# A change to a kernel

A Trainium2 kernel in Tile for eight cores. Each change is traced through the code before it is run; then its result is given, and at the end why.

## The inputs

From the reference program:

~~~python
D_MODEL = 1024
BATCH = 1
SEQ = 256
DEPTH = 1
C_CONV = D_MODEL
K_CONV = 31
HEAD_DIM = 64
N_HEADS = D_MODEL // HEAD_DIM
N_KV_HEADS = N_HEADS // 8
GROUP = N_HEADS // N_KV_HEADS
WINDOW = 128
Q_BLOCK = 128
N_EXPERTS = 32
TOP_K = 4
D_FF = D_MODEL
SWIGLU_LIMIT = 7.0
SWIGLU_ALPHA = 1.702
MOE_BLOCK = 128
EPS = 1e-5
N_GLU = 2 * C_CONV
N_Q = N_HEADS * HEAD_DIM
N_KV = N_KV_HEADS * HEAD_DIM
N_GATE = 2 * D_MODEL
N_IN = N_GLU + N_Q + 2 * N_KV + N_GATE
kernel_name = "hybrid_conformer_swa_sink_alibi_moe"
_drawn_inputs = setup_float32
def setup_float32(seed: int = 0) -> dict:
    key = jax.random.key(0)
    ks = jax.random.split(key, 26)
    f = jnp.float32
    nrm = lambda k, shape, s: jax.random.normal(k, shape, f) * s
    D, F, E = D_MODEL, D_FF, N_EXPERTS
    return {
        "x": nrm(ks[0], (BATCH, SEQ, D), 1.0),
        "g_mix": 1.0 + nrm(ks[1], (D,), 0.05),
        "w_in": nrm(ks[2], (D, N_IN), D ** -0.5),
        "b_in": nrm(ks[3], (N_IN,), 0.02),
        "conv_w": nrm(ks[4], (K_CONV, C_CONV), K_CONV ** -0.5),
        "conv_b": nrm(ks[5], (C_CONV,), 0.02),
        "conv_ln_g": 1.0 + nrm(ks[6], (C_CONV,), 0.05),
        "conv_ln_b": nrm(ks[7], (C_CONV,), 0.02),
        "w_conv_out": nrm(ks[8], (C_CONV, D), C_CONV ** -0.5),
        "b_conv_out": nrm(ks[9], (D,), 0.02),
        "attn_sinks": nrm(ks[10], (N_HEADS,), 0.5),
        "w_attn_out": nrm(ks[11], (N_Q, D), N_Q ** -0.5),
        "b_attn_out": nrm(ks[12], (D,), 0.02),
        "w_out": nrm(ks[13], (D, D), D ** -0.5),
        "g_ffn": 1.0 + nrm(ks[14], (D,), 0.05),
        "w_router": nrm(ks[15], (D, E), D ** -0.5),
        "b_router": nrm(ks[16], (E,), 0.01),
        "w_gate": nrm(ks[17], (E, D, F), D ** -0.5),
        "b_gate": nrm(ks[18], (E, F), 0.02),
        "w_up": nrm(ks[19], (E, D, F), D ** -0.5),
        "b_up": nrm(ks[20], (E, F), 0.02),
        "w_down": nrm(ks[21], (E, F, D), F ** -0.5),
        "b_down": nrm(ks[22], (E, D), 0.02),
        "g_final": 1.0 + nrm(ks[23], (D,), 0.05),
    }
def setup_float32(seed=0):
    import zlib
    import numpy as np
    out = dict(_drawn_inputs(seed))
    spreads = {}
    factors = {'conv_ln_b': 3.074, 'b_gate': 6.501, 'b_up': 8.0, 'b_down': 6.139}
    for name, (base, spread) in spreads.items():
        noise = np.random.default_rng([zlib.crc32(name.encode()), seed]).standard_normal(out[name].shape)
        drawn = base * np.exp(spread * noise) if base else spread * noise
        out[name] = __import__('jax').numpy.asarray(drawn.astype(out[name].dtype))
    for name, factor in factors.items():
        out[name] = (out[name] * factor).astype(out[name].dtype)
    return out
def setup_inputs():
    return {k: jnp.asarray(v).astype(jnp.bfloat16) for k, v in setup_float32(0).items()}
~~~

## The kernel

This version passes the check below.

~~~python
from contextlib import ExitStack
from concourse import mybir
import concourse.bass as bass
import numpy as np
BF = mybir.dt.bfloat16
F32 = mybir.dt.float32
ALU = mybir.AluOpType
ACT = mybir.ActivationFunctionType
AX = mybir.AxisListType
ENG = mybir.EngineType
G8 = [list(range(8))]
EIGHT = ("core_a", "core_b", "hbm")
CAP = 64
NBUF = 7
NBUF2 = 3
DEPTH = 4
W2 = (7, 8, 9)
EPS = 1e-5
def input_shard_spec():
    v8 = (EIGHT,)
    return {
        "conv_b": v8, "conv_ln_g": v8, "conv_ln_b": v8, "b_conv_out": v8, "b_attn_out": v8,
        "conv_w": (None, EIGHT),
        "w_conv_out": (None, EIGHT), "w_attn_out": (None, EIGHT), "w_out": (EIGHT, None),
        "w_gate": (EIGHT, None, None), "w_up": (EIGHT, None, None), "w_down": (EIGHT, None, None),
        "b_gate": (EIGHT, None), "b_up": (EIGHT, None), "b_down": (EIGHT, None),
        "attn_sinks": (EIGHT,),
    }
def kernel(tc, ins, outs):
    nc = tc.nc
    V, S, P, T, Y = nc.vector, nc.scalar, nc.gpsimd, nc.tensor, nc.sync
    slopes_np = np.array([[-(2.0 ** (-(i + 1) / 2.0)) for i in range(16)]], dtype=np.float32)
    slopes_d = nc.inline_tensor(slopes_np, name="slopes_d")
    def row(ap):
        return ap.rearrange("(o n) -> o n", o=1)
    with ExitStack() as es:
        sb = es.enter_context(tc.sbuf_pool(name="sb", bufs=1))
        wp = es.enter_context(tc.tile_pool(name="wts", bufs=NBUF))
        pp = es.enter_context(tc.psum_pool(name="ps", bufs=8))
        late = es.enter_context(ExitStack())
        early_cm = tc.sbuf_pool(name="early", bufs=1)
        early = early_cm.__enter__()
        es.enter_context(tc.manual_schedule(engines={ENG.PE, ENG.DVE, ENG.Activation, ENG.Pool, ENG.SP}))
        STAG = dict(xg="ug", rv2="og", fin="hfa", ysb="part", part2="rv", x3="sg0", hfb="OT", ob="OT", rmoj="u10", rmfj="u10",
                    hTf="u11", wrf="sg1", g4="aT1", sli="aT0")
        ETAG = dict(wca="x", junk2="hT", sc="dg", gt="wkk", st="pT", dgr="e6", t0="e1", za="e1", tb="e2", sq="e3", vsb="e3b", w1="e4", w2="e5", qw="e1", kw="e2", gw0="e2", gw1="e5",
                    t1="e1", d_="e4", th="e5", dd="e6", yy="dg", dgv="e2")
        def tl(shape, dt=BF, name=None):
            return sb.tile(shape, dt, name=name, tag=STAG.get(name, name))
        def el(shape, dt=BF, name=None):
            return early.tile(shape, dt, name=name, tag=ETAG.get(name, name))
        def ps(name):
            return pp.tile([128, 512], F32, tag="ps", name=name)
        def psb(name):
            return pp.tile([128, 1024], BF, tag="ps", name=name)
        onf = tl([128, 128], F32, name="onf")
        V.memset(onf[:], 1.0 / 1024.0)
        stg = tl([8, 512], F32, name="stg")
        ug = tl([128, 8, 256], name="ug")
        og = tl([128, 8, 256], name="og")
        rv = tl([128, 8, 256], name="rv")
        hfa = tl([128, 2, 1024], name="hfa")
        Wa = tl([128, 2, 32], F32, name="Wa")
        prev = []
        def paced(out, in_, depth=DEPTH):
            d = Y.dma_start(out=out, in_=in_)
            if depth and len(prev) >= depth:
                tc.add_manual_dep(d.ins, prev[-depth].ins.name, mybir.DependencyInfo(mybir.DependencyClass.Sync, mybir.DependencyReason.DATA), reason="pace")
            prev.append(d)
        x = el([128, 2, 1024], name="x")
        xd = ins["x"][0].rearrange("(t p) d -> p t d", p=128)
        b_in = ins["b_in"]
        rowa = tl([50, 128], name="rowa")
        rowb = tl([44, 128], name="rowb")
        wi = ins["w_in"].rearrange("(k p) n -> p k n", p=128)
        wz = el([128, 8, 6, 128], name="wz")
        wo = el([128, 1024], name="wo")
        for t in range(2):
            Y.dma_start(out=x[:, t, :], in_=xd[:, t, :])
        Y.dma_start(out=rowa[42:50, :], in_=ins["g_mix"].rearrange("(j n) -> j n", j=8))
        Y.dma_start(out=rowa[0:42, :], in_=b_in.rearrange("(j n) -> j n", j=42))
        Y.dma_start(out=rowb[0:31, :], in_=ins["conv_w"][:, :])
        Y.dma_start(out=rowb[31:32, :], in_=row(ins["conv_b"]))
        pid = nc.partition_id()
        c128 = pid * 128
        kv = pid // 4
        for j, off in ((0, 0), (1, 1024)):
            S.dma_start(out=wz[:, :, j, :], in_=wi[:, :, bass.ds(c128 + off, 128)])
        wkk = el([128, 8, 128], name="wkk")
        Y.dma_start(out=wkk[:, :, 0:64], in_=wi[:, :, bass.ds(kv * 64 + 3072, 64)])
        Y.dma_start(out=wz[:, :, 2, :], in_=wi[:, :, bass.ds(c128 + 2048, 128)])
        Y.dma_start(out=wz[:, :, 3, 64:128], in_=wi[:, :, bass.ds(kv * 64 + 3200, 64)])
        for j, off in ((4, 3328), (5, 4352)):
            paced(wz[:, :, j, :], wi[:, :, bass.ds(c128 + off, 128)])
        iop = el([128, 128], F32, name="iop")
        P.iota(iop[:], [[1, 128]], base=0, channel_multiplier=-1, allow_small_or_imprecise_dtypes=True)
        mh = tl([128, 2], F32, name="mh")
        V.memset(mh[:], -0.5)
        wrm = tl([128, 2], F32, name="wrm")
        S.activation(wrm[:], mh[:, 0:2], ACT.Tanh)
        onb = tl([128, 128], name="onb")
        V.memset(onb[:], 1.0)
        idb = tl([128, 128], name="idb")
        V.tensor_scalar(idb[:], iop[:], 0.0, None, ALU.is_equal)
        idf = tl([128, 128], F32, name="idf")
        V.tensor_scalar(idf[:], iop[:], 0.0, None, ALU.is_equal)
        on1 = tl([128, 128], F32, name="on1")
        V.memset(on1[:], 1.0)
        u = el([128, 286], name="u")
        V.memset(u[:, 0:30], 0.0)
        def warm(n):
            p_ = ps("warm")
            for i in range(2 * n):
                T.matmul(p_[:, 0:128], onb[:], onb[:], start=True, stop=True)
        kb = tl([128, 1], name="kb")
        for h in range(2):
            P.dma_start(out=kb[h * 64:(h + 1) * 64, :], in_=b_in[3072:3200].rearrange("(n o) -> n o", o=1)[bass.ds(kv * 64, 64), :])
        slp = tl([128, 2], F32, name="slp")
        P.dma_start(out=slp[:], in_=slopes_d[:, bass.ds(pid * 2, 2)].broadcast_to([128, 2]))
        dst = el([128, 384], F32, name="dst")
        P.iota(dst[:, 0:128], [[-1, 128]], base=0, channel_multiplier=1, allow_small_or_imprecise_dtypes=True)
        P.iota(dst[:, 128:384], [[-1, 256]], base=128, channel_multiplier=1, allow_small_or_imprecise_dtypes=True)
        with tc.collective(replica_groups=G8, shared_outs=[stg[:], ug[:], og[:], rv[:], hfa[:], Wa[:]], sems=9) as cc:
            warm(10)
            ss = tl([128, 2], F32, name="ss")
            junk = el([128, 1024], name="junk2")
            V.scalar_tensor_tensor(junk[:], x[:, 0, :], 1.0, x[:, 0, :], ALU.mult, ALU.mult, accum_out=ss[:, 0:1])
            S.activation(junk[:], x[:, 1, :], ACT.Square, accum_out=ss[:, 1:2])
            pts = [psb(f"hTp{k2}") for k2 in range(4)]
            def xt(t):
                for k in range(8):
                    T.transpose(pts[k // 2][:, (k % 2) * 256 + t * 128: (k % 2) * 256 + (t + 1) * 128], x[:, t, k * 128:(k + 1) * 128], idb[:])
            xt(0)
            pr = psb("pr")
            T.transpose(pr[:, 0:50], rowa[:], idb[0:50, 0:50])
            xt(1)
            cv = tl([128, 50], F32, name="cv")
            V.tensor_copy(cv[:], pr[:, 0:50])
            hT = el([128, 8, 256], name="hT")
            rs = tl([128, 2], F32, name="rs")
            for k2 in range(4):
                if k2 < 2:
                    V.tensor_tensor(hT[:, 2 * k2:2 * k2 + 2, :], pts[k2][:, 0:512].rearrange("p (a b) -> p a b", a=2),
                                    cv[:, 42 + 2 * k2:44 + 2 * k2].unsqueeze(2).broadcast_to([128, 2, 256]), ALU.mult)
                    if k2 == 0:
                        V.tensor_scalar(rs[:], ss[:], 1.0 / 1024.0, EPS, ALU.mult, ALU.add)
                else:
                    for kk in range(2):
                        k = k2 * 2 + kk
                        S.activation(hT[:, k, :], pts[k2][:, kk * 256:(kk + 1) * 256], ACT.Copy, scale=cv[:, 42 + k:43 + k])
            P.tensor_tensor(rs[:], rs[:], mh[:, 0:2], ALU.pow)
            def zmm(j, name):
                p_ = ps(name)
                for k in range(8):
                    T.matmul(p_[:, 0:256], wz[:, k, j, :], hT[:, k, :], start=(k == 0), stop=(k == 7))
                return p_
            prw = psb("prw")
            T.transpose(prw[:, 0:32], rowb[0:32, :], idb[0:32, 0:32])
            cw = tl([128, 32], F32, name="cw")
            V.tensor_scalar(cw[:, 0:31], prw[:, 0:31], 0.5, None, ALU.mult)
            V.tensor_copy(cw[:, 31:32], prw[:, 31:32])
            cb = tl([128, 5], F32, name="cb")
            V.tensor_copy(cb[:, 0:3], cv[:, 0:24].rearrange("p (j e) -> p j e", e=8)[:, :, bass.ds(pid, 1)])
            V.tensor_copy(cb[:, 3:5], cv[:, 26:42].rearrange("p (j e) -> p j e", e=8)[:, :, bass.ds(pid, 1)])
            hb = tl([128, 5], F32, name="hb")
            V.tensor_scalar(hb[:], cb[:], 0.5, None, ALU.mult)
            pa = zmm(0, "pglua")
            dgr = el([128, 2, 128], F32, name="dgr")
            for t in range(2):
                V.tensor_scalar(dgr[:, t, :], idf[:], rs[:, t:t + 1], None, ALU.mult)
            prb = ps("prb")
            T.matmul(prb[:, 0:256], on1[:], dgr[:].rearrange("p a b -> p (a b)"), start=True, stop=True)
            rb = el([128, 256], F32, name="rb")
            pb = zmm(1, "pglub")
            dg = el([128, 31, 128], name="dg")
            def diag(eng, lo, hi):
                for k in range(lo, hi):
                    if eng is S:
                        S.activation(dg[:, k, :], idb[:], ACT.Copy, scale=cw[:, k:k + 1])
                    else:
                        eng.tensor_scalar(dg[:, k, :], idb[:], cw[:, k:k + 1], None, ALU.mult)
            diag(V, 0, 5)
            diag(S, 8, 11)
            diag(P, 14, 20)
            S.copy(rb[:], prb[:, 0:256])
            w1 = el([128, 256], F32, name="w1")
            V.tensor_tensor(w1[:], pa[:, 0:256], rb[:], ALU.mult)
            za = el([128, 256], F32, name="za")
            S.activation(za[:], w1[:], ACT.Identity, bias=cb[:, 0:1])
            w2 = el([128, 256], F32, name="w2")
            V.tensor_tensor(w2[:], pb[:, 0:256], rb[:], ALU.mult)
            tb = el([128, 256], F32, name="tb")
            S.activation(tb[:], w2[:], ACT.Tanh, bias=hb[:, 1:2], scale=0.5)
            diag(V, 5, 8)
            diag(S, 11, 14)
            V.scalar_tensor_tensor(u[:, 30:286], tb[:], 1.0, za[:], ALU.add, ALU.mult)
            diag(V, 20, 31)
            P.tensor_copy(wkk[:, :, 64:128], wkk[:, :, 0:64])
            pc = ps("pconv")
            for k in range(31):
                T.matmul(pc[:, 0:256], dg[:, k, :], u[:, k:k + 256], start=(k == 0), stop=(k == 30))
            P.affine_select(dst[:, 0:128], dst[:, 0:128], [[-1, 128]], ALU.is_ge, 1e30, base=0, channel_multiplier=1)
            P.affine_select(dst[:, 128:384], dst[:, 128:384], [[-1, 256]], ALU.is_ge, 1e30, base=128, channel_multiplier=1)
            P.affine_select(dst[:, 128:384], dst[:, 128:384], [[1, 256]], ALU.is_ge, 1e30, base=-1, channel_multiplier=-1)
            snk = tl([128, 2], name="snk")
            P.dma_start(out=snk[:], in_=row(ins["attn_sinks"]).broadcast_to([128, 2]))
            bv = tl([128, 64], name="bv")
            P.dma_start(out=bv[:], in_=row(b_in[3200:3328])[:, bass.ds(kv * 64, 64)].broadcast_to([128, 64]))
            rowc = tl([12, 128], name="rowc")
            for i, nm in enumerate(("conv_ln_g", "conv_ln_b", "b_conv_out", "b_attn_out")):
                P.dma_start(out=rowc[i:i + 1, :], in_=row(ins[nm]))
            P.dma_start(out=rowc[4:12, :], in_=ins["g_ffn"].rearrange("(j n) -> j n", j=8))
            vsb = el([128, 256], name="vsb")
            V.tensor_scalar(vsb[:], pc[:, 0:256], cw[:, 31:32], None, ALU.add)
            sq = el([128, 256], name="sq")
            S.activation(sq[:], vsb[:], ACT.Square)
            st = el([1, 512], F32, name="st")
            pst = [ps("pstat0"), ps("pstat1")]
            T.matmul(pst[0][0:1, 0:256], onb[:, 0:1], vsb[:], start=True, stop=True)
            T.matmul(pst[1][0:1, 0:256], onb[:, 0:1], sq[:], start=True, stop=True)
            V.tensor_copy(st[:, 0:256], pst[0][0:1, 0:256])
            S.copy(st[:, 256:512], pst[1][0:1, 0:256])
            inc = cc.remote_dma_broadcast_einops(stg[:], st[:], remote_sem=cc.sems[0], repeat="R p f -> S (R p) f")
            cc.wait_inc(cc.sems[0], inc, acquire=[stg[:]])
            wca = el([128, 2, 8, 128], name="wca")
            for i, nm in enumerate(("w_conv_out", "w_attn_out")):
                paced(wca[:, i, :, :], ins[nm].rearrange("(k p) n -> p k n", p=128))
            paced(wo[:], ins["w_out"][:, :])
            pk = ps("pk")
            for k in range(8):
                T.matmul(pk[:, 0:256], wkk[:, k, :], hT[:, k, :], start=(k == 0), stop=(k == 7))
            kbf = tl([128, 1], F32, name="kbf")
            V.tensor_copy(kbf[:], kb[:])
            kw = el([128, 256], F32, name="kw")
            V.tensor_tensor(kw[:], pk[:, 0:256], rb[:], ALU.mult)
            kT = el([128, 256], name="kT")
            V.tensor_scalar(kT[:], kw[:], kbf[:], None, ALU.add)
            pq = zmm(2, "pq")
            qw = el([128, 256], F32, name="qw")
            V.tensor_tensor(qw[:], pq[:, 0:256], rb[:], ALU.mult)
            qT = el([128, 256], name="qT")
            V.tensor_scalar(qT[:], qw[:], cb[:, 2:3], 0.125, ALU.add, ALU.mult)
            pv = ps("pv")
            vv = el([128, 2, 64], name="vv")
            for t in range(2):
                for k in range(8):
                    T.matmul(pv[:, t * 64:(t + 1) * 64], hT[:, k, t * 128:(t + 1) * 128], wz[:, k, 3, 64:128], start=(t + k == 0), stop=(t == 1 and k == 7))
            sc = el([128, 2, 384], F32, name="sc")
            mx = tl([128, 2, 2], F32, name="mx")
            for hd in range(2):
                p_ = ps(f"psc{hd}")
                r = slice(hd * 64, hd * 64 + 64)
                T.matmul(p_[:, 0:128], qT[r, 0:128], kT[r, 0:128], start=True, stop=False)
                T.matmul(p_[:, 128:384], qT[r, 128:256], kT[r, 0:256], start=False, stop=True)
                V.scalar_tensor_tensor(sc[:, hd, :], dst[:], slp[:, hd:hd + 1], p_[:, 0:384], ALU.mult, ALU.add)
            snf = tl([128, 2, 1], F32, name="snf")
            nm_ = tl([128, 2, 2], F32, name="nm_")
            ee = tl([128, 2, 2], F32, name="ee")
            V.tensor_reduce(mx[:, :, 0:1], sc[:, :, 0:128], AX.X, ALU.max)
            V.tensor_copy(snf[:, :, 0], snk[:])
            V.tensor_reduce(mx[:, :, 1:2], sc[:, :, 128:384], AX.X, ALU.max)
            for t in range(2):
                V.scalar_tensor_tensor(vv[:, t, :], pv[:, t * 64:(t + 1) * 64], rs[:, t:t + 1], bv[:], ALU.mult, ALU.add)
            V.tensor_tensor(mx[:], mx[:], snf[:].broadcast_to([128, 2, 2]), ALU.max)
            V.tensor_scalar(nm_[:], mx[:], -1.0, None, ALU.mult)
            V.tensor_tensor(ee[:], nm_[:], snf[:].broadcast_to([128, 2, 2]), ALU.add)
            sm = tl([128, 2, 2], F32, name="sm")
            pe = el([128, 2, 384], name="pe")
            for hd in range(2):
                for n, sl in ((0, slice(0, 128)), (1, slice(128, 384))):
                    S.activation(pe[:, hd, sl], sc[:, hd, sl], ACT.Exp, bias=nm_[:, hd, n:n + 1], accum_out=sm[:, hd, n:n + 1])
            S.activation(ee[:], ee[:], ACT.Exp)
            gt = el([128, 2, 256], F32, name="gt")
            gw = [zmm(4, "pgate0")]
            pm = ps("pmean")
            for t in range(2):
                for i in range(2):
                    T.matmul(pm[:, t * 2 + i:t * 2 + i + 1], stg[:, i * 256 + t * 128:i * 256 + (t + 1) * 128], onf[0:8, 0:1], start=(t + i == 0), stop=(t + i == 2))
            pmb = ps("pmb")
            T.matmul(pmb[:, 0:256], onf[0:8, :], stg[:, 0:256], start=True, stop=True)
            pr2 = psb("pr2")
            T.transpose(pr2[:, 0:12], rowc[:], idb[0:12, 0:12])
            gw.append(zmm(5, "pgate1"))
            va = tl([128, 2], F32, name="va")
            pmv = pm[:, 0:4].rearrange("p (t i) -> p i t", t=2)
            vm = tl([128, 2], F32, name="vm")
            V.tensor_copy(vm[:], pmv[:, 0, :])
            V.tensor_tensor(va[:], vm[:], vm[:], ALU.mult)
            V.scalar_tensor_tensor(va[:], pmv[:, 1, :], EPS, va[:], ALU.add, ALU.subtract)
            P.tensor_tensor(va[:], va[:], mh[:], ALU.pow)
            cl = tl([128, 14], F32, name="cl")
            V.tensor_copy(cl[:, 0:12], pr2[:, 0:12])
            V.tensor_scalar(cl[:, 12:14], pr2[:, 0:2], 0.5, None, ALU.mult)
            t0 = el([128, 256], F32, name="t0")
            V.tensor_scalar(t0[:], pc[:, 0:256], cw[:, 31:32], None, ALU.add)
            V.tensor_tensor(t0[:], t0[:], pmb[:, 0:256], ALU.subtract)
            dgv = el([128, 2, 128], F32, name="dgv")
            for t in range(2):
                V.tensor_scalar(dgv[:, t, :], idf[:], va[:, t:t + 1], None, ALU.mult)
            T.matmul(pmb[:, 256:512], on1[:], dgv[:].rearrange("p a b -> p (a b)"), start=True, stop=True)
            V.tensor_tensor(sm[:], sm[:], ee[:], ALU.add)
            V.reciprocal(sm[:], sm[:])
            for hd in range(2):
                for n, sl in ((0, slice(0, 128)), (1, slice(128, 384))):
                    V.tensor_scalar(pe[:, hd, sl], pe[:, hd, sl], sm[:, hd, n:n + 1], None, ALU.mult)
            d_ = el([128, 256], F32, name="d_")
            V.tensor_tensor(d_[:], t0[:], pmb[:, 256:512], ALU.mult)
            dd = el([128, 256], F32, name="dd")
            V.tensor_scalar(dd[:], d_[:], cl[:, 12:13], cl[:, 13:14], ALU.mult, ALU.add)
            th = el([128, 256], F32, name="th")
            S.activation(th[:], dd[:], ACT.Tanh)
            pT = el([128, 2, 3, 128], name="pT")
            for hd in range(2):
                p_ = psb(f"ppT{hd}")
                for b in range(3):
                    T.transpose(p_[:, b * 128:(b + 1) * 128], pe[:, hd, b * 128:(b + 1) * 128], idb[:])
                pt_ = p_[:, 0:384].rearrange("p (a b) -> p a b", a=3)
                if hd == 0:
                    V.tensor_copy(pT[:, hd, :, :], pt_)
                else:
                    S.copy(pT[:, hd, :, :], pt_)
            uT = el([128, 256], name="uT")
            V.scalar_tensor_tensor(uT[:], th[:], 1.0, dd[:], ALU.add, ALU.mult)
            incu = cc.remote_dma_broadcast_einops(ug[:], uT[:], remote_sem=cc.sems[1], repeat="R p f -> S p R f")
            po = ps("po")
            for hd in range(2):
                r = slice(hd * 64, hd * 64 + 64)
                T.matmul(po[r, 0:128], vv[:, 0, :], pT[:, hd, 0, :], start=True, stop=False)
                T.matmul(po[r, 128:256], vv[:, 0, :], pT[:, hd, 1, :], start=False, stop=False)
                T.matmul(po[r, 128:256], vv[:, 1, :], pT[:, hd, 2, :], start=False, stop=True)
            oT = el([128, 256], name="oT")
            V.tensor_copy(oT[:], po[:, 0:256])
            inco = cc.remote_dma_broadcast_einops(og[:], oT[:], remote_sem=cc.sems[2], repeat="R p f -> S p R f")
            cc.wait_inc(cc.sems[1], incu, acquire=[ug[:]])
            cc.wait_inc(cc.sems[2], inco, acquire=[og[:]])
            for i in range(2):
                g_ = el([128, 256], F32, name=f"gw{i}")
                V.tensor_tensor(g_[:], gw[i][:, 0:256], rb[:], ALU.mult)
                S.activation(gt[:, i, :], g_[:], ACT.Tanh, bias=hb[:, 3 + i:4 + i], scale=0.5)
                S.activation(gt[:, i, :], gt[:, i, :], ACT.Copy, bias=0.5, scale=0.5)
            xo = tl([128, 256], name="xo")
            wr = tl([128, 8, 32], name="wr")
            br = tl([32, 32], name="br")
            g4 = tl([4, 2, 256], name="g4")
            bgu = tl([128, 3, 4, 128], name="bgu")
            V.memset(bgu[:], 0.0)
            for t in range(2):
                P.dma_start(out=xo[t * 64:(t + 1) * 64, :], in_=xd[:, t, :][bass.ds(pid * 16, 16), :].rearrange("p (q f) -> (p q) f", q=4))
            P.dma_start(out=wr[:], in_=ins["w_router"].rearrange("(k p) n -> p k n", p=128))
            P.dma_start(out=br[:], in_=row(ins["b_router"]).broadcast_to([32, 32]))
            for i, nm in enumerate(("g_ffn", "g_final")):
                P.dma_start(out=g4[:, i, :], in_=ins[nm].rearrange("(q f) -> q f", q=4))
            sli = tl([4, 128], F32, name="sli")
            P.iota(sli[:].rearrange("p (a b) -> p a b", b=4), [[0, 32], [1, 4]], base=0, channel_multiplier=-1, allow_small_or_imprecise_dtypes=True)
            blk = tl([128, 128], F32, name="blk")
            P.affine_select(blk[:].rearrange("p (a b) -> p a b", b=4), onf[:].rearrange("p (a b) -> p a b", b=4),
                            [[-4, 32], [0, 4]], ALU.is_ge, 0.0, base=0, channel_multiplier=1)
            P.affine_select(blk[:].rearrange("p (a b) -> p a b", b=4), blk[:].rearrange("p (a b) -> p a b", b=4),
                            [[4, 32], [0, 4]], ALU.is_ge, 0.0, base=3, channel_multiplier=-1)
            wrf = tl([128, 8, 32], F32, name="wrf")
            P.tensor_tensor(wrf[:], wr[:], cl[:, 4:12].unsqueeze(2).broadcast_to([128, 8, 32]), ALU.mult)
            brf = tl([32, 32], F32, name="brf")
            P.tensor_copy(brf[:], br[:])
            io64 = tl([128, CAP], F32, name="io64")
            P.iota(io64[:], [[1, CAP]], base=1, channel_multiplier=0, allow_small_or_imprecise_dtypes=True)
            upt = tl([128, 128], name="upt")
            V.tensor_scalar(upt[:], iop[:], 0.0, None, ALU.is_gt)
            warm(8)
            yy = el([128, 2, 256], F32, name="yy")
            for i, a_ in enumerate((ug, og)):
                p_ = ps(f"py{i}")
                for r in range(8):
                    T.matmul(p_[:, 0:256], wca[:, i, r, :], a_[:, r, :], start=(r == 0), stop=(r == 7))
                V.scalar_tensor_tensor(yy[:, i, :], p_[:, 0:256], cl[:, 2 + i:3 + i], gt[:, i, :], ALU.add, ALU.mult)
            yT = el([128, 256], name="yT")
            V.tensor_tensor(yT[:], yy[:, 0, :], yy[:, 1, :], ALU.add)
            part = tl([128, 2048], name="part")
            incs = []
            for t in range(2):
                for hf_ in range(2):
                    p_ = ps(f"px{t}{hf_}")
                    T.matmul(p_[:], yT[:, t * 128:(t + 1) * 128], wo[:, hf_ * 512:(hf_ + 1) * 512], start=True, stop=True)
                    o_ = part[:, t * 1024 + hf_ * 512: t * 1024 + (hf_ + 1) * 512]
                    if hf_ == 0:
                        V.tensor_copy(o_, p_[:])
                    else:
                        S.copy(o_, p_[:])
                inc = cc.remote_dma_broadcast_einops(rv[t * 64:(t + 1) * 64, :, :], part[:, t * 1024:(t + 1) * 1024], remote_sem=cc.sems[3 + t], rearrange="R (S p) (q f) -> S (p q) R f", sizes=dict(q=4))
                incs.append(inc)
            for t in range(2):
                cc.wait_inc(cc.sems[3 + t], incs[t], acquire=[rv[t * 64:(t + 1) * 64, :, :]])
            sel = tl([4, 128], name="sel")
            V.tensor_scalar(sel[:], sli[:], 0.0, None, ALU.is_equal)
            pgq = ps("pgq")
            T.matmul(pgq[:], sel[:], g4[:].rearrange("p a b -> p (a b)"), start=True, stop=True)
            gq = tl([128, 2, 256], name="gq")
            V.tensor_copy(gq[:].rearrange("p a b -> p (a b)"), pgq[:])
            sft = tl([128, 8, CAP], name="sft")
            for i, nm in enumerate(("b_gate", "b_up", "b_down")):
                P.dma_start(out=bgu[0:8, i, :, :], in_=ins[nm].rearrange("e (t f) -> t e f", t=8))
            P.tensor_scalar(bgu[0:8, 2, :, :], bgu[0:8, 2, :, :], 2.0, None, ALU.mult)
            warm(12)
            p2 = ps("px2")
            for r in range(8):
                T.matmul(p2[:, 0:256], idb[:], rv[:, r, :], start=(r == 0), stop=(r == 7))
            x2 = tl([128, 256], F32, name="x2")
            V.tensor_tensor(x2[:], p2[:, 0:256], xo[:], ALU.add)
            def sumsq(src, nm):
                s1 = tl([128, 1], F32, name=nm + "s")
                jk = tl([128, 256], F32, name=nm + "j")
                S.activation(jk[:], src, ACT.Square, accum_out=s1[:])
                return s1
            def rstd(pz, n, nm):
                r1 = tl([n, 1], F32, name=nm)
                V.tensor_scalar(r1[:], pz, EPS, None, ALU.add)
                P.tensor_tensor(r1[:], r1[:], mh[0:n, 0:1], ALU.pow)
                return r1
            s1 = sumsq(x2[:], "rmf")
            pht = ps("pht")
            for j in range(2):
                T.transpose(pht[:, j * 128:(j + 1) * 128], x2[:, j * 128:(j + 1) * 128], idf[:])
            hTf = tl([128, 2, 4, 32], F32, name="hTf")
            V.tensor_copy(hTf[:], pht[:, 0:256].rearrange("p (j a q) -> p j q a", j=2, q=4))
            pz = ps("pz")
            T.matmul(pz[0:32, 0:1], blk[:].rearrange("p (a b) -> p a b", b=4)[:, :, 0], s1[:], start=True, stop=True)
            pz2 = ps("pz2")
            T.matmul(pz2[:, 0:1], blk[:], s1[:], start=True, stop=True)
            r32 = rstd(pz[0:32, 0:1], 32, "r32")
            r128 = rstd(pz2[:, 0:1], 128, "r128")
            pl = ps("plog")
            for q in range(4):
                for j in range(2):
                    T.matmul(pl[0:32, 0:32], hTf[:, j, q, :], wrf[:, q * 2 + j, :], start=(q + j == 0), stop=(q == 3 and j == 1))
            lg = tl([32, 32], F32, name="lg")
            V.scalar_tensor_tensor(lg[:], pl[0:32, 0:32], r32[:], brf[:], ALU.mult, ALU.add)
            m8 = tl([32, 8], F32, name="m8")
            V.max(m8[:], lg[:])
            nmx = tl([32, 1], F32, name="nmx")
            V.tensor_scalar(nmx[:], m8[:, 0:1], -1.0, None, ALU.mult)
            ex = tl([32, 32], F32, name="ex")
            S.activation(ex[:], lg[:], ACT.Exp, bias=nmx[:])
            hfb = tl([128, 256], name="hfb")
            V.scalar_tensor_tensor(hfb[:], x2[:], r128[:], gq[:, 0, :], ALU.mult, ALU.mult)
            inch = [cc.remote_dma_broadcast_einops(hfa[:, t, :], hfb[t * 64:(t + 1) * 64, :], remote_sem=cc.sems[5 + t], repeat="R (p q) f -> S (R p) (q f)", sizes=dict(q=4)) for t in range(2)]
            sl_ = tl([32, 1], F32, name="sl_")
            ew = tl([32, 32], F32, name="ew")
            V.scalar_tensor_tensor(ew[:], lg[:], m8[:, 3:4], ex[:], ALU.is_ge, ALU.mult, accum_out=sl_[:])
            V.reciprocal(sl_[:], sl_[:])
            V.tensor_scalar(ew[:], ew[:], sl_[:], None, ALU.mult)
            incw = [cc.remote_dma_broadcast_einops(Wa[:, t, :], ew[t * 16:(t + 1) * 16, :], remote_sem=cc.sems[7 + t], repeat="R p e -> S (R p) e") for t in range(2)]
            for t in range(2):
                cc.wait_inc(cc.sems[5 + t], inch[t], acquire=[hfa[:, t, :]])
            for t in range(2):
                cc.wait_inc(cc.sems[7 + t], incw[t], acquire=[Wa[:, t, :]])
            warm(14)
            V.tensor_scalar(sft[:], iop[:, 0:8].unsqueeze(2).broadcast_to([128, 8, CAP]), 0.0, None, ALU.is_equal)
        early_cm.__exit__(None, None, None)
        wp2 = late.enter_context(tc.tile_pool(name="wts2", bufs=NBUF2, reuse_waits="tile"))
        wt = {}
        def stream(e, nm):
            t_ = (wp2 if len(wt) in W2 else wp).tile([128, 8, 1024], BF, tag="w", name=f"{nm}{e}")
            src = ins[nm][e].rearrange("(k p) n -> p k n", p=128)
            for k in range(8):
                paced(t_[:, k, :], src[:, k, :])
            wt[(e, nm)] = t_
        for e in range(4):
            stream(e, "w_gate")
            stream(e, "w_up")
            if e:
                stream(e - 1, "w_down")
        stream(3, "w_down")
        Wl = tl([128, 2, 4], F32, name="Wl")
        mk = tl([128, 2, 4], name="mk")
        V.tensor_scalar(mk[:], Wa[:, :, bass.ds(pid * 4, 4)], 0.0, None, ALU.is_gt)
        V.tensor_copy(Wl[:], Wa[:, :, bass.ds(pid * 4, 4)])
        pp_ = ps("ppos")
        T.matmul(pp_[:, 0:4], upt[:], mk[:, 0, :], start=True, stop=False)
        T.matmul(pp_[:, 4:8], onb[:], mk[:, 0, :], start=False, stop=False)
        T.matmul(pp_[:, 4:8], upt[:], mk[:, 1, :], start=False, stop=True)
        pos = tl([128, 2, 4], F32, name="pos")
        V.scalar_tensor_tensor(pos[:], pp_[:, 0:8].rearrange("p (t e) -> p t e", t=2), 1.0, mk[:], ALU.add, ALU.mult)
        O = tl([128, 8, CAP], name="O")
        V.tensor_tensor(O[:], io64[:].unsqueeze(1).broadcast_to([128, 8, CAP]), pos[:].rearrange("p t e -> p (t e)").unsqueeze(2).broadcast_to([128, 8, CAP]), ALU.is_equal)
        xg = tl([128, 8, 4 * CAP], name="xg")
        for k2 in range(4):
            p_ = ps(f"pg{k2}")
            for kk in range(2):
                k = k2 * 2 + kk
                for t in range(2):
                    T.matmul(p_[:, kk * 256:(kk + 1) * 256], hfa[:, t, k * 128:(k + 1) * 128],
                             O[:, t * 4:(t + 1) * 4, :].rearrange("p e s -> p (e s)"), start=(t == 0), stop=(t == 1))
            o_ = xg[:, k2 * 2:k2 * 2 + 2, :].rearrange("p a b -> p (a b)")
            if k2 % 2 == 0:
                V.tensor_copy(o_, p_[:])
            else:
                S.copy(o_, p_[:])
        OW = tl([128, 8, CAP], name="OW")
        hw = tl([128, 8], F32, name="hw")
        V.tensor_scalar(hw[:], Wl[:].rearrange("p t e -> p (t e)"), 0.5, None, ALU.mult)
        P.tensor_tensor(OW[:], O[:], hw[:].unsqueeze(2).broadcast_to([128, 8, CAP]), ALU.mult)
        ysb = tl([128, 2, 1024], name="ysb")
        aTs = {}
        def gate_up(e):
            pgu = []
            for i, nm in enumerate(("w_gate", "w_up")):
                w_ = wt[(e, nm)]
                p_ = ps(f"p{nm}{e}")
                T.matmul(p_[:], bgu[:, i, e, :], sft[:].rearrange("p a b -> p (a b)"), start=True, stop=False)
                for k in range(8):
                    for ft in range(8):
                        o_ = p_[:, ft * 64:(ft + 1) * 64]
                        T.matmul(o_, w_[:, k, ft * 128:(ft + 1) * 128], xg[:, k, e * CAP:(e + 1) * CAP], start=False, stop=(k == 7 and ft == 7))
                pgu.append(p_)
            g1 = sb.tile([128, 512], BF, tag=f"g1{e % 2}", name=f"g1_{e}")
            V.tensor_scalar(g1[:], pgu[0][:], 7.0, None, ALU.min)
            sg = sb.tile([128, 512], BF, tag=f"sg{e % 2}", name=f"sg_{e}")
            S.activation(sg[:], g1[:], ACT.Tanh, scale=0.851)
            u1 = sb.tile([128, 512], BF, tag=f"u1{e % 2}", name=f"u1_{e}")
            V.tensor_scalar(u1[:], pgu[1][:], 7.0, -7.0, ALU.min, ALU.max)
            V.scalar_tensor_tensor(g1[:], u1[:], 1.0, g1[:], ALU.add, ALU.mult)
            aT = sb.tile([128, 8, CAP], BF, tag=f"aT{e % 2}", name=f"aT_{e}")
            V.scalar_tensor_tensor(aT[:].rearrange("p a b -> p (a b)"), sg[:], 1.0, g1[:], ALU.add, ALU.mult)
            aTs[e] = aT
        yTs = {}
        def down(e):
            wd = wt[(e, "w_down")]
            p_ = ps(f"pyt{e}")
            T.matmul(p_[:], bgu[:, 2, e, :], sft[:].rearrange("p a b -> p (a b)"), start=True, stop=False)
            for k in range(8):
                for dt in range(8):
                    T.matmul(p_[:, dt * 64:(dt + 1) * 64], wd[:, k, dt * 128:(dt + 1) * 128], aTs[e][:, k, :], start=False, stop=(k == 7 and dt == 7))
            yt = sb.tile([128, 8, CAP], BF, tag=f"sg{e % 2}", name=f"yt{e}")
            S.copy(yt[:].rearrange("p a b -> p (a b)"), p_[:])
            yTs[e] = yt
        def turn(e):
            r = slice((e % 2) * 64, (e % 2) * 64 + 64)
            p_ = psb(f"pyr{e}")
            for dt in range(8):
                T.transpose(p_[r, dt * 128:(dt + 1) * 128], yTs[e][:, dt, :], idb[:])
            V.tensor_copy(ysb[r, e // 2, 0:512], p_[r, 0:512])
            S.copy(ysb[r, e // 2, 512:1024], p_[r, 512:1024])
        def down_last():
            e = 3
            wd = wt[(e, "w_down")]
            r = slice(64, 128)
            py = [ps(f"pyd{e}{hf_}") for hf_ in range(2)]
            for dt in range(8):
                T.matmul(py[dt // 4][r, (dt % 4) * 128:(dt % 4 + 1) * 128], sft[:, dt, :], bgu[:, 2, e, :], start=(dt % 4 == 0), stop=False)
            for ft in range(8):
                for hf_ in range(2):
                    T.matmul(py[hf_][r, :], aTs[e][:, ft, :], wd[:, ft, hf_ * 512:(hf_ + 1) * 512], start=False, stop=(ft == 7))
            V.tensor_copy(ysb[r, e // 2, 0:512], py[0][r, :])
            S.copy(ysb[r, e // 2, 512:1024], py[1][r, :])
        gate_up(0)
        pow_ = psb("pow")
        for pr_ in range(2):
            for t in range(2):
                T.transpose(pow_[:, (pr_ * 2 + t) * 128:(pr_ * 2 + t + 1) * 128],
                            OW[:, t * 4 + pr_ * 2: t * 4 + pr_ * 2 + 2, :].rearrange("p e s -> p (e s)"), idb[:])
        OT = tl([128, 2, 2, 128], name="OT")
        V.tensor_copy(OT[:].rearrange("p a b c -> p (a b c)"), pow_[:, 0:512])
        gate_up(1)
        down(0)
        gate_up(2)
        turn(0)
        down(1)
        gate_up(3)
        turn(1)
        down(2)
        part2 = tl([128, 2048], name="part2")
        rv2 = tl([128, 8, 256], name="rv2")
        fin = tl([128, 2, 1024], name="fin")
        with tc.collective(replica_groups=G8, shared_outs=[rv2[:], fin[:]], sems=4) as cc:
            pcb = {}
            for t in range(2):
                for hf_ in range(2):
                    cs = slice(hf_ * 512, (hf_ + 1) * 512)
                    p_ = ps(f"pcb{t}{hf_}")
                    T.matmul(p_[:], OT[:, 0, t, :], ysb[:, 0, cs], start=True, stop=False)
                    pcb[(t, hf_)] = p_
            turn(2)
            down_last()
            incs = []
            for t in range(2):
                for hf_ in range(2):
                    cs = slice(hf_ * 512, (hf_ + 1) * 512)
                    p_ = pcb[(t, hf_)]
                    T.matmul(p_[:], OT[:, 1, t, :], ysb[:, 1, cs], start=False, stop=True)
                    o_ = part2[:, t * 1024 + hf_ * 512: t * 1024 + (hf_ + 1) * 512]
                    if hf_ == 0:
                        V.tensor_copy(o_, p_[:])
                    else:
                        S.copy(o_, p_[:])
                incs.append(cc.remote_dma_broadcast_einops(rv2[t * 64:(t + 1) * 64, :, :], part2[:, t * 1024:(t + 1) * 1024], remote_sem=cc.sems[t], rearrange="R (S p) (q f) -> S (p q) R f", sizes=dict(q=4)))
            for t in range(2):
                cc.wait_inc(cc.sems[t], incs[t], acquire=[rv2[t * 64:(t + 1) * 64, :, :]])
            p3 = ps("px3")
            T.matmul(p3[:, 0:256], idf[:], x2[:], start=True, stop=False)
            warm(7)
            for r in range(8):
                T.matmul(p3[:, 0:256], idb[:], rv2[:, r, :], start=False, stop=(r == 7))
            ob = tl([128, 256], name="ob")
            s1 = sumsq(p3[:, 0:256], "rmo")
            pz3 = ps("pz3")
            T.matmul(pz3[:, 0:1], blk[:], s1[:], start=True, stop=True)
            r3 = rstd(pz3[:, 0:1], 128, "r3")
            V.scalar_tensor_tensor(ob[:], p3[:, 0:256], r3[:], gq[:, 1, :], ALU.mult, ALU.mult)
            incs = [cc.remote_dma_broadcast_einops(fin[:, t, :], ob[t * 64:(t + 1) * 64, :], remote_sem=cc.sems[2 + t], repeat="R (p q) f -> S (R p) (q f)", sizes=dict(q=4)) for t in range(2)]
            for t in range(2):
                cc.wait_inc(cc.sems[2 + t], incs[t], acquire=[fin[:, t, :]])
        for t in range(2):
            Y.dma_start(out=outs[0][0][t * 128:(t + 1) * 128, :], in_=fin[:, t, :])
~~~

## The check

Each version is built for the chip and then run in the instruction-level simulator with its race detector on. The run must end, and the outputs must be finite and agree with the reference within bounds. A version can fail by a data race, a semaphore race, a deadlock, NaN or inf, wrong values, a read of memory that it has not written, or a refusal by the build. The simulator fills memory that was never written with NaN and refuses most reads of bytes that still belong to an earlier tile. Tile gives a tile its slot at its first write; tiles of one tag take their slots in the order in which the code first writes them, while other ready work may be reordered; a deadlock over slots is found when the kernel is built. The race detector takes semaphore waits and drains, with what follows from them, as order. Queue order serves between TensorE's matmuls and transposes, except in the row-tile case below; on another engine it does not order a compute instruction's write after an earlier compute instruction's read, whatever the distance. It also counts as data races, when nothing orders them, two engines on one PSUM bank and 32-partition quadrant, reads included; two matmuls from different row tiles of one tiling mode into one bank and quadrant; and two Pool instructions in which different Q7 cores both read or both write the same 16 partitions, the cores being counted from each operand's start partition. A wait on an engine's compute instruction covers its earlier compute instructions. Most reads of SBUF or PSUM bytes last written under another tensor's name are refused, padding included.

## Change 1, to the kernel above

~~~diff
--- before.py
+++ after.py
@@ -11,6 +11,7 @@
 G8 = [list(range(8))]
 EIGHT = ("core_a", "core_b", "hbm")
 CAP = 64
+OVF_ENGINES = (ENG.PE, ENG.DVE, ENG.Activation, ENG.Pool)
 NBUF = 7
 NBUF2 = 3
 DEPTH = 4
@@ -41,7 +42,7 @@
         early_cm = tc.sbuf_pool(name="early", bufs=1)
         early = early_cm.__enter__()
         es.enter_context(tc.manual_schedule(engines={ENG.PE, ENG.DVE, ENG.Activation, ENG.Pool, ENG.SP}))
-        STAG = dict(xg="ug", rv2="og", fin="hfa", ysb="part", part2="rv", x3="sg0", hfb="OT", ob="OT", rmoj="u10", rmfj="u10",
+        STAG = dict(ov="ug", hO="og", aO="rv", gO="u10", sO="sg0", uO="u11", xg="ug", rv2="og", fin="hfa", ysb="part", part2="rv", x3="sg0", hfb="OT", ob="OT", rmoj="u10", rmfj="u10",
                     hTf="u11", wrf="sg1", g4="aT1", sli="aT0")
         ETAG = dict(wca="x", junk2="hT", sc="dg", gt="wkk", st="pT", dgr="e6", t0="e1", za="e1", tb="e2", sq="e3", vsb="e3b", w1="e4", w2="e5", qw="e1", kw="e2", gw0="e2", gw1="e5",
                     t1="e1", d_="e4", th="e5", dd="e6", yy="dg", dgv="e2")
@@ -363,6 +364,7 @@
             P.tensor_copy(brf[:], br[:])
             io64 = tl([128, CAP], F32, name="io64")
             P.iota(io64[:], [[1, CAP]], base=1, channel_multiplier=0, allow_small_or_imprecise_dtypes=True)
+            P.memset(io64[:, 30:64], -5.0)
             upt = tl([128, 128], name="upt")
             V.tensor_scalar(upt[:], iop[:], 0.0, None, ALU.is_gt)
             warm(8)
@@ -551,7 +553,16 @@
                     T.matmul(py[hf_][r, :], aTs[e][:, ft, :], wd[:, ft, hf_ * 512:(hf_ + 1) * 512], start=False, stop=(ft == 7))
             V.tensor_copy(ysb[r, e // 2, 0:512], py[0][r, :])
             S.copy(ysb[r, e // 2, 512:1024], py[1][r, :])
+        pcn = ps("pcn")
+        T.matmul(pcn[0:1, 0:8], onb[:, 0:1], mk[:].rearrange("p t e -> p (t e)"), start=True, stop=True)
+        cn = tl([1, 8], F32, name="cn")
+        V.tensor_copy(cn[:], pcn[0:1, 0:8])
+        V.tensor_tensor(cn[:, 0:4], cn[:, 0:4], cn[:, 4:8], ALU.add)
+        V.tensor_reduce(cn[:, 4:5], cn[:, 0:4], AX.X, ALU.max)
+        cni = tl([1, 1], mybir.dt.int32, name="cni")
+        V.tensor_copy(cni[:], cn[:, 4:5])
         gate_up(0)
+        most = nc.values_load(cni[:], engines=OVF_ENGINES, min_val=0, max_val=256)
         pow_ = psb("pow")
         for pr_ in range(2):
             for t in range(2):
@@ -566,6 +577,50 @@
         down(1)
         gate_up(3)
         turn(1)
+        ov = tl([128, 2, 1024], name="ov")
+        P.memset(ov[:], 0.0)
+        with tc.If(most > 30):
+            Wov = tl([128, 2, 4], F32, name="Wov")
+            V.scalar_tensor_tensor(Wov[:], pos[:], 30.5, Wl[:], ALU.is_gt, ALU.mult)
+            V.tensor_scalar(Wov[:], Wov[:], 0.5, None, ALU.mult)
+            hO = tl([128, 8, 256], name="hO")
+            p_ = psb("phO")
+            for k2 in range(4):
+                for kk in range(2):
+                    for t in range(2):
+                        k = k2 * 2 + kk
+                        T.transpose(p_[:, kk * 256 + t * 128:kk * 256 + (t + 1) * 128], hfa[:, t, k * 128:(k + 1) * 128], idb[:])
+                V.tensor_copy(hO[:, 2 * k2:2 * k2 + 2, :].rearrange("p a b -> p (a b)"), p_[:, 0:512])
+            aO = tl([128, 8, 256], name="aO")
+            ow = [wp.tile([128, 8, 1024], BF, tag="w", name=f"ow{i}") for i in range(3)]
+            pO = [ps(f"pO{i}") for i in range(3)]
+            gO = tl([128, 256], name="gO")
+            sO = tl([128, 256], name="sO")
+            uO = tl([128, 256], name="uO")
+            for e in range(4):
+                for i, nm in enumerate(("w_gate", "w_up", "w_down")):
+                    P.dma_start(out=ow[i][:], in_=ins[nm][e].rearrange("(k p) n -> p k n", p=128))
+                for ft in range(8):
+                    for i in range(2):
+                        p_ = pO[i]
+                        T.matmul(p_[:, 0:256], bgu[:, i, e, :], sft[:, ft, 0:1].broadcast_to([128, 256]), start=True, stop=False)
+                        for k in range(8):
+                            T.matmul(p_[:, 0:256], ow[i][:, k, ft * 128:(ft + 1) * 128], hO[:, k, :], start=False, stop=(k == 7))
+                    V.tensor_scalar(gO[:], pO[0][:, 0:256], 7.0, None, ALU.min)
+                    S.activation(sO[:], gO[:], ACT.Tanh, scale=0.851)
+                    V.tensor_scalar(uO[:], pO[1][:, 0:256], 7.0, -7.0, ALU.min, ALU.max)
+                    V.scalar_tensor_tensor(gO[:], uO[:], 1.0, gO[:], ALU.add, ALU.mult)
+                    V.scalar_tensor_tensor(aO[:, ft, :], sO[:], 1.0, gO[:], ALU.add, ALU.mult)
+                for t in range(2):
+                    for hf_ in range(2):
+                        p_ = pO[2]
+                        for dt in range(4):
+                            for c in range(2):
+                                T.matmul(p_[c * 64:(c + 1) * 64, dt * 128:(dt + 1) * 128], sft[:, hf_ * 4 + dt, :], bgu[:, 2, e, :], start=(dt == 0), stop=False)
+                        for ft in range(8):
+                            T.matmul(p_[:], aO[:, ft, t * 128:(t + 1) * 128], ow[2][:, ft, hf_ * 512:(hf_ + 1) * 512], start=False, stop=(ft == 7))
+                        o_ = ov[:, t, hf_ * 512:(hf_ + 1) * 512]
+                        V.scalar_tensor_tensor(o_, p_[:], Wov[:, t, e:e + 1], o_, ALU.mult, ALU.add)
         down(2)
         part2 = tl([128, 2048], name="part2")
         rv2 = tl([128, 8, 256], name="rv2")
@@ -576,7 +631,8 @@
                 for hf_ in range(2):
                     cs = slice(hf_ * 512, (hf_ + 1) * 512)
                     p_ = ps(f"pcb{t}{hf_}")
-                    T.matmul(p_[:], OT[:, 0, t, :], ysb[:, 0, cs], start=True, stop=False)
+                    T.matmul(p_[:], idb[:], ov[:, t, cs], start=True, stop=False)
+                    T.matmul(p_[:], OT[:, 0, t, :], ysb[:, 0, cs], start=False, stop=False)
                     pcb[(t, hf_)] = p_
             turn(2)
             down_last()
~~~

### Trace

**Step 1. The hunks in order.**
- `OVF_ENGINES`: names PE, DVE, Activation and Pool.
- `STAG`: ov→`ug`, hO→`og`, aO→`rv`, gO→`u10`, sO→`sg0`, uO→`u11`.
- `P.memset(io64[:, 30:64], -5.0)`: alters slot numbers 31 to 64.
- `pcn`, `cn`, `cni`, `values_load`: one PSUM tile, two small SBUF tiles, a register on four engines.
- `ov`, memset, and `tc.If(most > 30)`: Wov, hO, aO, three `w` tiles, four PSUM tiles, Pool DMAs.
- Combine: `idb @ ov` becomes the first matmul of each `pcb` group.

**Step 2. Do the changed slot numbers drop or double a token?** `pos` is (rank + 1) times the mask: 0 for an unchosen token, else 1, 2, and so on. `io64` now holds 1..30, then -5. A token at 1 matches column 0, one at 30 matches column 29, one at 31 matches nothing, and 0 never equals -5. The overflow weight uses `pos[:], 30.5, ... ALU.is_gt`: 30 gives 0 and 31 gives its weight. The two sets partition the tokens. Columns 30..63 of `O` are zeros, so `xg` is zero there; the bias still yields finite values, and `OW` weighs them by 0. The memset follows the iota on Pool over the same partitions, and Tile tracks that write-after-write.

**Step 3. Is the count right and its operands legal?** `pcn[0:1, 0:8]` is `onb[:, 0:1]` (M = 1) against `mk` as [128, 8]: exact sums of 0 and 1 in fp32. `cn[:, 0:4]` adds the two halves in place over an identical pattern. The maximum goes to `cn[:, 4:5]`, which the reduce does not read. `cni` is int32 from an integral float, at most 256, the stated bound. With 256 × 4 / 32 = 32 tokens per expert on average, many cores take the branch. Each new name is written whole or over exactly the bytes read.

**Step 4. Can the load block an engine for ever?** The loads stand after `gate_up(0)`. They need V's copy to `cni`, which stands before `gate_up(0)` on V and needs only `pcn` on PE, earlier still. No cycle. The If holds instructions of T, V, S and P, all of which got the register; SP has none inside. How the builder treats SP at the If is not printed.

**Step 5. Slots of tag `w`.** Stream order is gate0, up0, gate1, up1, down0, gate2, up2, down1, gate3, up3, down2, down3. Numbers 7, 8, 9 go to `wp2`. In `wp`: seven slots with gate0, up0, gate1, up1, down0, gate2, up2, then down2 over gate0 and down3 over up0. The three `ow` tiles come next, over gate1, up1 and down0. These are last read by `gate_up(1)` and `down(0)`, before the If on PE. down2 and down3 stay untouched for `down(2)` and `down_last`. No circular wait.

**Step 6. Slots of the shared single-buffer tags.**
- `ug`: ug, xg, ov. The last xg read is in `gate_up(3)`, ahead of the ov memset.
- `og`: og, hO, rv2. `rv`: rv, aO, part2.
- `u10`: rmfj, u1_0, u1_2, gO, rmoj. `u11`: hTf, u1_1, u1_3, uO; u1_3 is read in `gate_up(3)`.
- `sg0`: sg_0, yt0, sg_2, sO, yt2. sg_2 is read in `gate_up(2)`, and yt2 comes in `down(2)`, after the If.

Could a peer write `rv2` while hO is still read, or `fin` while the If transposes `hfa`? Both are `shared_outs` of the second collective, opened after the If and `down(2)`. Their slots are gained only after hO and hfa are released, so the peers' permission follows these reads. The builder's own lines for that signal are not shown.

**Step 7. Space.** sb, with each tile padded to 32 bytes, sums to about 47,360 bytes: the four 4 KiB exchange tiles, part 4096, bgu 3072, stg 2048, about twenty of 1 KiB, the rest small. The ten weight tiles take 163,840, giving 211,200. The growth is cn, cni and Wov, 96 bytes: 211,296 against about 208 KiB. It fits by about 1.5 KB; the reused tags grow nowhere (ov, hO, aO are 4096 each; gO, sO, uO are 512 in 1024-byte slots).

**Step 8. PSUM inside the If.** phO and pO0 to pO2 are four of eight banks. Before it, everything except what evacuation still holds is finished. `phO` takes bf16 columns 0..511, 1 KiB; for k2 = 1 the transposes wait for V's copy of k2 = 0 under Tile. pO[0] and pO[1] carry start on the bias matmul and then add eight.
For pO[2], are the bits cleared where needed? dt = 0, c = 0 clears partitions 0..63, and c = 1 clears 64..127. The Trainium skill's PSUM page limits a clear to the bank and the quadrants written, so neither undoes the other. dt = 1..3 find clear bits and overwrite new columns; all 512 columns are then written, and the eight full matmuls add. K is 128 throughout, so there is one row tile.

**Step 9. Values inside the If.** Gate bias: out[m, n] = sum of `bgu[p, i, e, m] * sft[p, ft, 0]`, which is `bgu[ft, i, e, m]`. hO holds [d, token] with token = t·128 + p, the order of `pos[:, t, e]`. aO is twice the activation, and bgu's down bias was doubled. Wov carries 0.5, as hw does. Down bias for (hf, dt) is row hf·4 + dt, columns dt·128: right. `o_` gathers e = 0..3 in bf16, a few roundings beside the bf16 of part2. Reading o_ and PSUM together gives V one PSUM tensor input, which is legal.

**Step 10. Rewrites over trips.** ow[0] for e = 1 is loaded after PE's last read in e = 0, gO is rewritten after ACT's read, and aO after the down matmuls. These are all tile accesses that Tile orders. The Pool DMA has 2 KiB runs, 1024 of them, 64 per engine, with equal dtypes: no cast. Whether SWDGE's ring takes a few such DMAs at once rests on the queue; the debugging page names the carveout limit but gives no count.

**Step 11. Combine.** `idb @ ov[:, t, cs]` with start, then OT[:, 0] without start, and OT[:, 1] later: one group per bank. ov is wholly zeroed outside the If, so an untaken branch leaves zeros, not unwritten bytes.

**Step 12. Weighing.** No certain fault was found. What remains is the builder's handling of an If with releases and semaphores inside it, and the narrow space margin. The riskiest new access is hO in the `og` slot ahead of remotely written rv2; the collective opened after the If with `shared_outs=[rv2[:], fin[:]]` closes it. The forecast is a pass.

Verdict before the run: it passes the check (chance of passing: 75 in 100).

### Result

The version passed the check.

## Why change 1 passed

A near version deadlocked:

~~~text
concourse.bass_interp.DeadlockException: Deadlock detected!
Tile sg_3_1633 (needed by I-1634, InstActivation from kernel.py::519) is waiting for a slot of tag 'sg1' of pool 'sb' (bufs=1); all of that tag's slots are held by yt1_1497.
If the tiles on a line above must be live at the same time, raise bufs= for their tag or give some of them another tag.
Core 0, ins I-1637, InstTensorScalarPtr from kernel.py::522 deadlocked waiting for instruction I-1634, InstActivation from kernel.py::519 to complete in instruction I-1637
Core 0, ins I-1639, InstTensorScalarPtr from kernel.py::524 deadlocked waiting for instruction I-1634, InstActivation from kernel.py::519 to complete in instruction I-1639
[cut]
~~~

From that version to this one (the hunks that bear on the fault; 2 others are left out):

~~~diff
--- before.py
+++ after.py
@@ -577,4 +577,5 @@
         down(1)
         gate_up(3)
+        turn(1)
         ov = tl([128, 2, 1024], name="ov")
         P.memset(ov[:], 0.0)
@@ -624,5 +622,4 @@
                         o_ = ov[:, t, hf_ * 512:(hf_ + 1) * 512]
                         V.scalar_tensor_tensor(o_, p_[:], Wov[:, t, e:e + 1], o_, ALU.mult, ALU.add)
-        turn(1)
         down(2)
         part2 = tl([128, 2048], name="part2")
~~~

The easiest break is the tag `sg1`, one slot shared in turn by `wrf`, `sg_1`, `yt1` and `sg_3`. `gate_up(3)` writes `sg_3` while `yt1` from `down(1)` is still held. The only readers of `yt1` are the PE transposes of `turn(1)`, which come later in code order. In the passing version `turn(1)` directly follows `gate_up(3)`. Its transposes need `yt1`, `idb` and a PSUM slot, not `sg_3`, so PE runs past the stalled activation and frees the slot.

The near version left `turn(1)` behind `tc.If(most > 30)`. Its message says that `sg_3` waits for a slot of `sg1`, all held by `yt1`. The waiting V instructions are likely the second `g1` write, which must follow the activation's read of `g1`, and the `aT` write, which reads `sg`. An If is scheduled as one unit (the rule on conditional blocks), and inside the `manual_schedule` region it keeps its place on the listed engines, so the freeing transposes could not be placed ahead of it, and the work before it could not finish without them. The message names the slot and its holder; that the If is the barrier is inferred from where `turn(1)` moved.

The base kernel has the same inverted order, `gate_up(3)` then `turn(1)`, protected because no If stands between. The hoisted `ow`, `pO` and `phO` tiles are not blamed by the message; what they alone would do is not run.

The trace in hindsight. The forecast was right, but the trace missed the deciding risk. Step 6 followed `ug`, `og`, `rv`, `u10`, `u11` and `sg0` and left out `sg1`, where `yt1` must be freed by `turn(1)` before the If; step 12 ranked `hO` in the `og` slot as riskiest instead. Step 7 is false in "about twenty of 1 KiB": there are 14; its total of 47,360 and the final 211,296 recount correctly. Steps 4 and 6 left the builder's lines for SP at the If and for the peers' permission unseen, and step 10 left the SWDGE ring capacity open. The pass settles the first two and the space margin for this build and simulator only; the ring on a chip stays open.

To carry over. When a `tc.If` is inserted into a software-pipelined order with single-slot tags under `manual_schedule`, list every tile written before it whose slot another tile, written before or inside the If, needs, and check that the read that frees the slot comes before the If.
